# A change to a kernel

A Trainium2 kernel in raw Bass. Each change is traced through the code before it is run; then its result is given, and at the end why.

## The inputs

From the reference program:

~~~python
D_MODEL = 1024
BATCH = 1
SEQ = 256
DEPTH = 2
CHUNK = 64
N_MEM = 256
NORM_EPS = 1e-6
NEG_BIG = -1e30
GATE_CLIP = 60.0
MIX_WIDTH = D_MODEL
POOL_WIDTH = MIX_WIDTH // 2
POOL_WINDOWS = (2, 4, 8, 16)
POOL_GROUPS = len(POOL_WINDOWS)
POOL_GROUP_DIM = POOL_WIDTH // POOL_GROUPS
REC_WIDTH = MIX_WIDTH - POOL_WIDTH
REC_EXPAND = 128
REC_HEADS = REC_WIDTH // REC_EXPAND
REC_HEAD_DIM = REC_WIDTH // REC_HEADS
ATT_HEADS = 16
ATT_HEAD_DIM = MIX_WIDTH // ATT_HEADS
BAND_CHUNKS = 8
BAND = (BAND_CHUNKS + 1) * CHUNK
REL_CLIP = 256
MEM_HEADS = 4
MEM_HEAD_DIM = D_MODEL // MEM_HEADS
FF_DIM = 4 * D_MODEL
N_EVEN = (DEPTH + 1) // 2
N_ODD = DEPTH // 2
N_A_LAYERS = DEPTH // 2
N_B_LAYERS = DEPTH - N_A_LAYERS
HEAD_DIM = 64
SB_HEADS = D_MODEL // HEAD_DIM
SWA_Q_HEADS = D_MODEL // HEAD_DIM
SWA_KV_HEADS = 4
SWA_GROUP = SWA_Q_HEADS // SWA_KV_HEADS
WINDOW = 128
Q_BLOCK = 128
D_FF = 2816
ROPE_THETA = 10000.0
RMS_EPS = 1e-6
FFN_RES_SCALE = 0.5
def setup_inputs(seed=0):
    out = dict(first_inputs(seed))
    for name, value in second_inputs(seed + 1).items():
        if name != "x":
            out[name + "_2"] = value
    return out
def setup_inputs(seed=0):
    import zlib
    import numpy as np
    out = dict(_drawn_inputs(seed))
    spreads = {}
    factors = {'rec_out_gain': 2.774,
     'rel_bias': 4.163,
     'ffn1_norm_2': 8.0,
     'mix_norm_2': 8.0,
     'ffn2_norm_2': 8.0,
     'kv_norm_2': 8.0,
     'swa_sinks_2': 200.0,
     'final_norm_2': 23.749}
    for name, (base, spread) in spreads.items():
        noise = np.random.default_rng([zlib.crc32(name.encode()), seed]).standard_normal(out[name].shape)
        drawn = base * np.exp(spread * noise) if base else spread * noise
        out[name] = __import__('jax').numpy.asarray(drawn.astype(out[name].dtype))
    for name, factor in factors.items():
        out[name] = (out[name] * factor).astype(out[name].dtype)
    return out
~~~

## The kernel

This version passes the check below. Parts that the changes do not touch are left out, as marked.

~~~python
from contextlib import ExitStack
import numpy as np
import concourse.bass as bass
from concourse import mybir
P = 128
S = 256
TB = S // P
D = 1024
KT = D // P
CH = 256
RAW = 3
RING = 3
# ... lines 13 to 15 left out
LOWEST = -3e38
REL = 256
# ... lines 18 to 24 left out
PAIRS = 8
HALVED = 2
PARTS = ("v0", "v1", "q0", "k0", "q1", "k1", "q2", "k2", "q3", "k3", "v2", "v3")
SCORES_BEHIND = {4: 0, 5: 1, 6: 2, 7: 3, 8: 4, 9: 5, 10: 6, 11: 7}
TURNS_BEHIND = {5: 0, 6: 1, 7: 2, 8: 3, 9: 4, 10: 5, 11: 6, 12: 7}
# ... lines 30 to 33 left out
        self.chunk, self.copied, self.added = chunk, copied, added
        self.hid, self.hid_hi, self.up, self.head, self.ctx, self.rot, self.front, self.summed = hid, hid_hi, up, head, ctx, rot, front, summed
def constants():
# ... lines 37 to 63 left out
    swa = []
    for b in range(TB):
        qq = q[b][:, None]
        kk = tok[None, :]
        seen = slice(0, (b + 1) * P)
        swa.append(np.where((qq - kk >= 0) & (qq - kk < 128), 0.0, NEG)[:, seen])
    t["swa"] = np.concatenate(swa, 1)
    t["strict"] = (i[:, None] < i[None, :])
    half = 32
    freq = np.float32(10000.0) ** (-np.arange(half, dtype=np.float32) / np.float32(half))
    ang = tok.astype(np.float32)[None, :] * freq[:, None].astype(np.float32)
    t["cos"] = np.tile(np.cos(ang), (4, 1))
    t["sin"] = np.tile(np.sin(ang), (4, 1))
    turn = np.zeros((P, P))
    for d in range(P):
        if d % 64 < half:
            turn[d + half, d] = -1.0
# ... lines 81 to 88 stand in the diff
def build(nc, a, out):
    f32 = mybir.dt.float32
# ... lines 91 to 99 left out
    def sem(name):
        return ctx.enter_context(nc.semaphore(name))
    with ctx:
# ... lines 103 to 113 left out
        ident = sb("ident", [P, P])
        zeros = sb("zeros", [P, 512], bf16)
# ... lines 116 to 120 left out
        Y = ctx.enter_context(nc.psum_tensor("Y", [P, 4, 512], f32))
        C = ctx.enter_context(nc.psum_tensor("C", [P, 4, 512], f32))
        used = [0]
        def room(cols, start=None):
            at = used[0] if start is None else start
            used[0] = at + cols
            assert used[0] <= 15872
            return arena[:, at:at + cols]
        def tiles(ap, n):
            return ap.rearrange("p (a b) -> p a b", a=n)
# ... lines 131 to 146 left out
        pool_w = tiles(room(4 * P), 4)
# ... lines 148 to 154 left out
        first_row, first_ones = scores[0:1, 0:D], scores[0:1, D:D + P]
        room(0, 0)
# ... lines 157 to 164 stand in the diff
        pr = [pr_all[:, i * 2 * S:(i + 1) * 2 * S] for i in range(3)]
        pT = [pT_all[:, i * 2 * S:(i + 1) * 2 * S] for i in range(3)]
        mask = room(SEEN)
        a_stat = tiles(room(5 * 32), 5)
        sinks = room(32)
# ... lines 170 to 176 stand in the diff
        rounded = mem_hl.rearrange("p a b c -> p (a b c)")
        keep_h, keep_l = ([tiles(rounded[:, (2 * k + i) * 2 * SEEN:(2 * k + i + 1) * 2 * SEEN], 2) for i in range(2)] for k in range(2))
        suffix_r, minus_r = (rounded[:, 8 * SEEN + k * P:8 * SEEN + (k + 1) * P] for k in range(2))
# ... lines 180 to 186 stand in the diff
        loaded = [sem(f"loaded{i}") for i in range(RAW)]
        hi_split = sem("hi_split")
# ... lines 189 to 197 left out
        x_ready = sem("x_ready")
# ... lines 199 to 218 left out
        stick_in, swa_in = sem("stick_in"), sem("swa_in")
# ... lines 220 to 235 left out
        scores_scaled = sem("scores_scaled")
        scores_max = sem("scores_max")
        probs_ready = sem("probs_ready")
        probs_scaled = sem("probs_scaled")
        probs_turned = sem("probs_turned")
        probs_copied = sem("probs_copied")
        probs_used = sem("probs_used")
# ... lines 243 to 249 stand in the diff
        fold_exp = sem("fold_exp")
        soft_ready = sem("soft_ready")
# ... lines 252 to 256 left out
        def weight(name, l):
            return a[name] if l is None else a[name][l]
        def col(name, l, c, off=0):
            first = c * CH + off
            return weight(name, l).rearrange("(k p) n -> p k n", p=P)[:, :, bass.ds(first, CH)]
        def wide_col(name, l, c):
            part, first = c % 2 * 512, c // 2 * 512
            return weight(name, l)[part:part + 512, first:first + 512].rearrange("(k p) n -> p k n", p=P)
        def source(spec):
            name, l, c, kind, _ = spec
            return wide_col(name, l, c) if kind == "W" else col(name, l, c)
        def row(name, l, r, off=0):
# ... lines 269 to 298 left out
        net = [("norm", "at"), ("even_cols", even_cols, even_to), ("even",), ("rows", "w_out_ab", 0),
# ... lines 300 to 318 left out
        N_REL, N_GLU = FF // CH, DFF // CH
# ... lines 320 to 346 left out
        before, so_far = [], dict(norm=0, rms=0, xn=0, turned=0, x=0, y=0, chunk=0, copied=0, hid=0,
                                  hid_hi=0, up=0, head=0, ctx=0, rot=0, front=0, summed=0, added=0)
# ... lines 349 to 353 left out
        att_added = [at.added for s, at in before if s[0] == "att"]
# ... lines 355 to 357 left out
        for s, at in before:
            if s[0] in ("post", "meanwhile"):
                gain_done.append((x_ready, at.x + TB))
            if s[0] in ("norm", "even_cols", "meanwhile"):
                gain_done.append((xn_ready, 2 * (at.xn + TB)))
        def behind_post(at):
# ... lines 364 to 369 stand in the diff
            return C[:, h % 4, :]
        def halves_of(pair):
# ... lines 372 to 391 left out
        def qkv_half(j, i, kind):
            to, parts, size = qkv_to[j][:, i, :], [Y[:, i, k * S:(k + 1) * S] for k in range(2)], 64 ** -0.5 if PARTS[j][0] == "q" else 1.0
# ... lines 394 to 405 left out
        def _(sp):
# ... lines 407 to 418 left out
            for s, at in before:
# ... lines 420 to 441 left out
                elif s[0] == "relu_ff":
                    l, end = s[1], n + 2 * N_REL - 1
# ... lines 444 to 450 left out
                elif s[0] == "swiglu":
                    wi, wo, l, end = s[1] + "_w_in_2", s[1] + "_w_out_2", s[2], n + 3 * N_GLU - 1
# ... lines 453 to 461 left out
                elif s == ("norm", "out"):
                    for b in range(TB):
                        for i in range(2):
                            sp.wait_ge(xn_ready, 2 * (at.xn + b) + i + 1)
                            part = slice(i * 512, (i + 1) * 512)
# ... lines 467 to 469 left out
        def _(pool):
            for i, factor in enumerate((1, 4, -4)):
                nc.gpsimd.memset(eps[:, i:i + 1], factor * EPS)
# ... lines 473 to 482 stand in the diff
            for s, at in before:
# ... lines 484 to 500 left out
                        pool.dma_start(to, src).then_inc(even_in, 16)
# ... lines 502 to 513 stand in the diff
                        nc.gpsimd.memset(tiles(bias[i], 2)[64:P, :, 192:S], NEG).then_inc(bias_masked, 1)
                    table = a["rel_reversed"]
                    def load_bias(p):
                        if p >= 2:
                            pool.wait_ge(scores_scaled, at.head + 2 * p - 2)
                        to = tiles(bias[p % 2], 2)
                        first = 2 * p * (2 * REL + 1) + REL - S + 1
                        for q, keys in ((0, S), (64, 192)):
                            src = bass.AP(table.tensor, first + q, [[1, 64], [2 * REL + 1, 2], [1, keys]])
                            pool.dma_start(to[q:q + 64, :, 0:keys], src).then_inc(bias_in[p % 2], 16)
                    load_bias(0)
                    load_bias(1)
# ... lines 526 to 532 stand in the diff
                        pool.dma_start(to, src).then_inc(stick_in, 16)
                    pool.wait_ge(stick_in, 48)
                    nc.gpsimd.tensor_scalar(unseen_b[:], mask[:, 0:P], -1.0, -NEG, ALU.add, ALU.mult).then_inc(unseen_ready, 1)
                    nc.gpsimd.tensor_copy(ident_b[:], ident[:]).then_inc(unseen_ready, 1)
        @block.scalar
        def _(act):
            seq = [0]
            def again(ins):
                seq[0] += 1
                ins.then_inc(act_seq, 1)
                act.wait_ge(act_seq, seq[0])
            def exp_and_ln():
                nc.scalar.preload_act_table_set("natural_log_exp_and_others")
            def hi(n, t=None):
# ... lines 547 to 552 left out
                nc.scalar.activation(w_hi[:, n % RING, :], raw[:, n % RAW, :], ACT.Copy).then_inc(hi_split, 1)
            def hi_front(n):
                act.wait_ge(half_in[n], 16)
                nc.scalar.activation(w_hi[:, n, 0:1024], raw[:, n, 0:1024], ACT.Copy).then_inc(half_hi, 1)
            def hi_back(n):
                act.wait_ge(loaded[n], 16)
                nc.scalar.activation(w_hi[:, n, 1024:2048], raw[:, n, 1024:2048], ACT.Copy).then_inc(hi_split, 1)
            def guess(src, b, at, shift=0):
                j = 2 * at.rms + b
                nc.scalar.activation(xn[:, b, :], src, ACT.Square, accum_out=stat[:, 0, j:j + 1]).then_inc(squared, 1)
# ... lines 563 to 566 left out
                nc.scalar.activation(stat[:, 2, j:j + 1], stat[:, 1, j:j + 1], ACT.Exp, scale=-0.5).then_inc(guessed, 1)
            def norm_guess(to, at, behind_rows=False):
                for b in range(TB):
# ... lines 570 to 575 left out
                    else:
                        act.wait_ge(x_ready, at.x - 1 + b)
                    guess(mem_x[:, b, :] if to == "mem" else x[:, b, :], b, at)
            def norm_hi(to, at, banks, blocks=range(TB)):
                for b in blocks:
                    for h in range(2):
                        act.wait_ge(xt_ready, at.turned + 2 * b + h + 1)
                        nc.scalar.activation((mem_h if to == "mem" else at_h)[:, 4 * h:4 * h + 4, b * P:(b + 1) * P],
                                             tiles(banks[:, 2 * b + h, :], 4), ACT.Copy).then_inc(at_hi, 1)
            def x_guess(b, at, shift=0):
                act.wait_ge(x_ready, at.x - 1 + b)
                guess(x[:, b, :], b, at, shift)
            def y_guess(b, at, shift=0):
                if b == 0:
                    act.wait_ge(y_ready, at.y)
# ... lines 591 to 605 stand in the diff
                if late:
                    hi(then.chunk - 2 + AHEAD)
# ... lines 608 to 634 left out
            def copied(i, specs, to, at):
                if specs[i][3] == "W":
                    if to[i] is not None:
                        first = (i - 1) % 4
                        act.wait_ge(chunk_done, at.chunk + i + 1)
                        nc.scalar.activation(to[i], C[:, first:first + 2, :], ACT.Copy).then_inc(cols_copied, 2)
# ... lines 641 to 648 left out
            def part_copied(i, kind, at):
# ... lines 650 to 658 left out
                else:
                    act.wait_ge(chunk_done, at.chunk + i + 1)
                    to, parts, size = qkv_half(i, 1, kind)
                    nc.scalar.activation(to, parts[0], ACT.Copy, scale=size).then_inc(half_copied, 1)
            def first_half_copied(i, kind, at):
                act.wait_ge(half_done, first_halves(at) + i - 1)
                to, parts, size = qkv_half(i, 0, kind)
# ... lines 666 to 757 left out
            def contexts(i, at, kind):
                if kind == "stick":
                    act.wait_ge(weights_used, 2 * i + 2)
                else:
                    act.wait_ge(probs_used, at.head + (i + 1 if kind == "mem" else 2 * i + 2))
                if kind == "mem":
                    nc.scalar.activation(at_h[:, 2 * i:2 * i + 2, :], tiles(ctx_bank(kind, i), 2), ACT.Copy).then_inc(ctx_hi, 1)
                elif kind == "band":
                    nc.scalar.activation(tiles(att_pair(0, i), 2), backwards(att_bank(i)), ACT.Copy).then_inc(ctx_hi, 1)
                else:
                    nc.scalar.activation(att_pair(0, i), att_bank(i), ACT.Copy).then_inc(ctx_hi, 1)
# ... lines 769 to 775 stand in the diff
                        j = 2 * i + b
                        last = nc.scalar.activation(pr[i % 3][:, b * S:(b + 1) * S], mem_bank(i)[:, b * S:(b + 1) * S], ACT.Exp,
                                                    bias=a_stat[:, 0, j:j + 1], scale=0.0625, accum_out=a_stat[:, 1, j:j + 1])
                    last.then_inc(probs_ready, 1)
                def mem_out(k):
                    act.wait_ge(probs_turned, h0 + k + 1)
                    if k >= 2:
                        act.wait_ge(probs_used, h0 + k - 1)
                    nc.scalar.activation(pT[k % 2], turn_bank(k), ACT.Copy).then_inc(probs_copied, 1)
# ... lines 785 to 801 left out
                mem_out(3)
                contexts(2, at, "mem")
# ... lines 804 to 820 stand in the diff
                def query(c):
                    act.wait_ge(chunk_done, n + c + 1)
                    if c < 2:
                        nc.scalar.activation(to[c], key_banks(c)[:, :, 0:S], ACT.Copy).then_inc(half_copied, 1)
                    else:
                        nc.scalar.activation(to[c], tiles(part_bank(c), 2), ACT.Copy).then_inc(cols_copied, 1)
# ... lines 827 to 830 left out
                exps("swa", 0, at)
                hi(n + 4)
                exps("swa", 1, at)
                query(2)
                exps("swa", 2, at)
                hi(n + 5)
                exps("swa", 3, at)
                query(3)
                contexts(0, at, "swa")
                exps("swa", 4, at)
# ... lines 841 to 843 left out
                exps("swa", 5, at)
                contexts(3, at, "swa")
                exps("swa", 6, at)
                exps("swa", 7, at)
# ... lines 848 to 853 left out
            def softplus(p):
                for h in (2 * p, 2 * p + 1):
                    act.wait_ge(folded, h + 1)
                    nc.scalar.activation(band_sc[h % 4], band_sc[h % 4], ACT.Exp, scale=-1.0).then_inc(fold_exp, 1)
# ... lines 858 to 888 left out
                            exps("band", SCORES_BEHIND[j - 1], at)
# ... lines 890 to 895 left out
            def even_cols_(specs, to, at):
                f = f_t.rearrange(flat)
                for i in range(len(specs)):
# ... lines 899 to 923 left out
                    elif i == 8:
# ... lines 925 to 931 left out
                        for g in range(4):
                            last = nc.scalar.activation(hid_pairs[0][:, g, :], Y[:, 2 + g // 2, g % 2 * S:(g % 2 + 1) * S], ACT.Copy,
                                                        scale=pscale[:, g:g + 1])
                        last.then_inc(mix_hi, 1)
            def even(at):
                act.wait_ge(decays_ready, 1)
                nc.scalar.activation(f_h, tiles(f_t.rearrange(flat), 4), ACT.Copy).then_inc(decays_hi, 1)
                for l in range(1 + len(LEVELS)):
# ... lines 940 to 942 left out
                    bank = 2 * (l % 2)
# ... lines 944 to 947 left out
                    nc.scalar.activation(to, sums, ACT.Exp).then_inc(level_exp, 1)
# ... lines 949 to 955 left out
                nc.scalar.activation(h_stat[:, 2, :], h_stat[:, 1, :], ACT.Exp, scale=-0.5).then_inc(rec_guessed, 1)
                hi(at.chunk + 1 + AHEAD)
                for b in range(TB):
                    act.wait_ge(rec_turned, b + 1)
                    nc.scalar.activation(at_h[:, 4:8, b * P:(b + 1) * P], tiles(C[:, b, :], 4), ACT.Copy).then_inc(rec_hi, 1)
            act.wait_ge(setup, 1)
            exp_and_ln()
            for i, (s, at) in enumerate(before):
                behind = net[i - 2 if net[i - 1][0] == "add" else i - 1][0] in ("rows", "att", "swa", "relu_ff", "swiglu")
                if s == ("norm", "same") or s[0] == "post" and net[i + 1] == ("norm", "ahead"):
                    continue
# ... lines 967 to 973 stand in the diff
                    post(at, behind)
# ... lines 975 to 980 left out
                elif s[0] == "rows":
                    rows(at, 2 if s[1] == "w_out_ab" else 0, 2 if net[i + 1][0] == "post" else 3)
# ... lines 983 to 996 left out
        def _(dve):
            V = nc.vector
            seq = [0]
            def again(ins):
                seq[0] += 1
                ins.then_inc(dve_seq, 1)
                dve.wait_ge(dve_seq, seq[0])
            def lo(n, t=None):
                if n >= N_CHUNKS:
                    return
                dve.wait_ge(hi_split, n + 1 if t is None else t * 6 + (n + 1))
# ... lines 1008 to 1100 left out
            def add_ahead(factor, at, then, doubled):
                add(factor, at, [0])
                norm_scale("at", then, [0], 0, 2)
                add(factor, at, [1])
                norm_lo("at", then, C, [0])
                if doubled:
                    lo_part(then.chunk - 1 + AHEAD, 0)
                    norm_scale("at", then, [1], 0, 2)
                    norm_lo("at", then, C, [1])
                    lo_part(then.chunk - 1 + AHEAD, 1).then_inc(lo_split, 1)
                    return
                lo_part(then.chunk - 1 + AHEAD, 0)
                norm_scale("at", then, [1], 0, 2)
                lo_part(then.chunk - 1 + AHEAD, 1).then_inc(lo_split, 1)
                norm_lo("at", then, C, [1])
# ... lines 1116 to 1129 left out
            def add(factor, at, blocks=range(TB)):
# ... lines 1131 to 1140 left out
            def added(i, to, at):
                dve.wait_ge(half_copied, at.added + i + 1)
                V.tensor_tensor(to[i], two_banks(i)[:, :, S:2 * S], to[i], ALU.add).then_inc(cols_added, 1)
            def part_added(i, k, kind, at):
                dve.wait_ge(half_copied, at.added + 2 * (i - 2) + k + 1)
                to, parts, size = qkv_half(i, k, kind)
# ... lines 1147 to 1240 left out
            def mem_att(at):
                n, h0 = at.chunk, at.head
                def mem_max(i):
                    two = slice(2 * i, 2 * i + 2)
                    dve.wait_ge(scores_ready, h0 + i + 1)
                    if i >= 2:
                        dve.wait_ge(probs_ready, h0 + i - 1)
                    V.reduce_max(a_stat[:, 4, two], tiles(mem_bank(i), 2), X).then_inc(scores_scaled, 1)
                    dve.wait_ge(scores_scaled, h0 + i + 1)
                    V.tensor_scalar(a_stat[:, 0, two], a_stat[:, 4, two], -0.0625, None, ALU.mult).then_inc(scores_max, 1)
                def mem_shares(k):
                    two = slice(2 * k, 2 * k + 2)
                    dve.wait_ge(probs_ready, h0 + k + 1)
# ... lines 1254 to 1269 left out
                added(3, q_to, at)
# ... lines 1271 to 1274 left out
                for i in range(4):
                    contexts(i, at, "mem")
# ... lines 1277 to 1283 stand in the diff
                    dve.wait_ge(scores_ready, h0 + h + 1)
                    if h >= 4:
# ... lines 1286 to 1311 stand in the diff
                    dve.wait_ge(probs_turned, at.head + h + 1)
                    if h >= 4:
                        dve.wait_ge(probs_used, at.head + h - 3)
                    V.tensor_copy(head_pT[h % 4], C[:, 2 + h % 2, 0:SEEN]).then_inc(probs_copied, 1)
            def swa(at):
                n, bank = at.chunk, lambda h: C[:, h % 2, :]
                def query_added(c):
                    dve.wait_ge(half_copied, at.added + c + 1)
                    V.tensor_tensor(q_to[c], key_banks(c)[:, :, S:2 * S], q_to[c], ALU.add).then_inc(cols_added, 1)
                lo(n + 2)
                query_added(0)
                rope_(qT, 0, at.rot, 0)
                query_added(1)
                dve.wait_ge(sink_ready, 1)
                maxima("swa", 0, at, bank)
# ... lines 1327 to 1361 stand in the diff
                probs_out(7, at)
                lo(n + 7)
# ... lines 1364 to 1366 left out
            def fold(p):
                for h in (2 * p, 2 * p + 1):
                    dve.wait_ge(z_ready, h + 1)
                    V.tensor_scalar(band_sc[h % 4].bitcast(i32), stick_bank(h)[:, 0:SEEN].bitcast(i32), 0x7FFFFFFF, None,
                                    ALU.bitwise_and).then_inc(folded, 1)
            def keeps(p):
                for h in (2 * p, 2 * p + 1):
                    dve.wait_ge(soft_ready, h + 1)
                    V.scalar_tensor_tensor(pair_pr[p % 3][:, h % 2, :], stick_bank(h)[:, 0:SEEN], 0.0, band_sc[h % 4],
                                           ALU.max, ALU.add).then_inc(keep_ready, 1)
# ... lines 1377 to 1383 left out
            def att(kind, at):
                if kind == "band":
                    dve.wait_ge(bias_masked, 2)
                for j in range(15):
# ... lines 1388 to 1392 left out
                    if p is not None:
                        if kind == "band":
                            maxima("band", p, at, lambda h: C[:, h % 2, :])
                        else:
                            fold(p)
                    if kind == "band" and j - 1 in TURNS_BEHIND:
                        probs_out(TURNS_BEHIND[j - 1], at)
                    for k in CONTEXTS_BEHIND.get(j - 1, ()) if j != 12 else ():
# ... lines 1401 to 1407 stand in the diff
                    if 2 <= j <= 9:
                        part_added(j, 0, kind, at)
                    if j == 11 and kind == "band":
                        contexts(4, at, kind)
                    lo(at.chunk + j + AHEAD)
            def rope_(t, c, done, bank=None):
                turned_to = Y[:, c if bank is None else bank, :]
                cos, sin = (rope[:, i:i + 1, :].broadcast_to([P, 2, S]) for i in range(2))
                dve.wait_ge(turned, done + c + 1)
                if c >= 1:
                    dve.wait_ge(rotated, done + c)
                V.tensor_tensor(tiles(rot[0], 2), halves(t, c), cos, ALU.mult)
                again(V.tensor_tensor(tiles(rot[1], 2), tiles(turned_to, 2), sin, ALU.mult))
                V.tensor_tensor(halves(t, c), tiles(rot[0], 2), tiles(rot[1], 2), ALU.add).then_inc(rotated, 1)
            def key_added(to, at):
# ... lines 1423 to 1429 stand in the diff
                norm_scale("same", at)
# ... lines 1431 to 1434 left out
            def even_cols_(n, at):
                f = f_t.rearrange(flat)
                by_block = lambda t: t[:, None, :].broadcast_to([P, TB, 512])
                for i in range(n):
# ... lines 1439 to 1456 left out
                    elif i == 5:
                        dve.wait_ge(even_in, 16 * 7)
                        by_head = g_t.rearrange("p b (h d) -> p (b h) d", h=4)
                        V.tensor_tensor(by_head, by_head, og[:, None, :].broadcast_to([P, 8, P]), ALU.mult).then_inc(gated, 1)
# ... lines 1461 to 1464 left out
                    elif i == 7:
                        V.tensor_tensor(tiles(xn[:, 0, :], 2), tiles(exp_f, 2), by_block(lb), ALU.mult).then_inc(lb_scaled, 1)
# ... lines 1467 to 1478 left out
            def even(at):
                dve.wait_ge(decays_hi, 1)
                V.tensor_tensor(f_l, tiles(f_t.rearrange(flat), 4), f_h.bitcast(f32), ALU.subtract).then_inc(decays_lo, 1)
                for l in range(2 + len(LEVELS)):
# ... lines 1483 to 1497 left out
                    if l >= 1:
                        dve.wait_ge(level_score, l + 1)
                        bank = 2 * (l % 2)
# ... lines 1501 to 1564 left out
        def _(pe):
            mm = nc.tensor.matmul
# ... lines 1567 to 1814 left out
            def relu_ff(at, same):
# ... lines 1816 to 1818 left out
                def down(j, t=None, blocks=range(TB), parts=range(2)):
                    end = j == N_REL - 1
# ... lines 1821 to 1860 left out
            def swiglu(at, same):
# ... lines 1862 to 1871 left out
                def down(j, t=None, blocks=range(TB), parts=range(2)):
                    pe.wait_ge(hid_lo, at.hid + j + 1 if t is None else t * 2 + (at.hid + j + 1))
                    end = j == N_GLU - 1
# ... lines 1875 to 1908 left out
            def mem_att(specs, at):
                h0 = at.head
# ... lines 1911 to 1919 left out
                def mem_turn(k):
                    pe.wait_ge(probs_scaled, h0 + k + 1)
                    pe.wait_ge(cols_added, at.added + 3)
                    if k >= 2:
                        pe.wait_ge(probs_copied, h0 + k - 1)
# ... lines 1925 to 1927 left out
                def mem_context(k):
                    pe.wait_ge(probs_copied, h0 + k + 1)
                    for half in range(2):
                        for kb in range(2):
                            first = k * S + half * P
# ... lines 1933 to 1953 left out
            def scores(kind, p, at, bank):
                for b, (first, end) in enumerate(SEEN_BLOCKS):
                    for h in (2 * p, 2 * p + 1):
                        keys = half_of(kT, h) if kind == "band" else kdup[64 * (h % 2):64 * (h % 2) + 64, h // 4, :]
                        last = mm(bank(h)[:, first:end], half_of(qT, h)[:, b * P:(b + 1) * P], keys[:, 0:end - first],
# ... lines 1959 to 1972 stand in the diff
                    for h in (2 * p, 2 * p + 1):
                        last = mm(to[64 * (h % 2):64 * (h % 2) + 64, kb * P:S], vt[:, kb, value(h) * 64:value(h) * 64 + 64],
# ... lines 1975 to 1977 left out
            def swa(at):
                n = at.chunk
                split = at.turned - 4
                def query(c, half):
                    if half == 0:
                        pe.wait_ge(rotated, at.rot + c - 1)
                    col_chunk(n + c, "T", at_h, at_l, part_bank(c), some=[half])
                def turn(c):
                    if c < 2:
                        pe.wait_ge(cols_added, at.added + c + 1)
                    else:
                        pe.wait_ge(cols_copied, at.copied + c - 1)
# ... lines 1990 to 1995 stand in the diff
                def pair_context(p):
                    pe.wait_ge(probs_copied, at.head + 2 * p + 2)
                    if p in (5, 6):
                        pe.wait_ge(scores_scaled, at.head + 2 * PAIRS)
# ... lines 2000 to 2002 left out
                def part_rows(r, b):
                    if r == 0:
                        if b == 0:
                            pe.wait_ge(rotated, at.rot + 4)
                        else:
                            pe.wait_ge(ctx_lo, at.ctx + 5)
# ... lines 2009 to 2019 stand in the diff
                two_lo(n, at_hl, key_banks(0))
# ... lines 2021 to 2086 left out
            def att(kind, specs, at):
# ... lines 2088 to 2092 left out
                for j in range(14):
# ... lines 2094 to 2113 left out
                    for p in CONTEXTS_BEHIND.get(j, ()):
                        pe.wait_ge(cols_copied, c0 + p // 2 + 1)
                        pe.wait_ge(weights_ready if kind == "stick" else probs_copied, (0 if kind == "stick" else at.head) + 2 * p + 2)
                        if p in (5, 6):
                            pe.wait_ge(weights_ready if kind == "stick" else scores_scaled, 14 if kind == "stick" else at.head + 16)
# ... lines 2119 to 2121 left out
                    if j in SCORES_BEHIND:
# ... lines 2123 to 2126 left out
                        else:
                            if p >= 1:
                                pe.wait_ge(scores_scaled, at.head + 2 * p)
                            scores("band", p, at, lambda h: C[:, h % 2, :])
                    if j in TURNS_BEHIND:
# ... lines 2132 to 2138 stand in the diff
            def rope_(t, c, bank):
# ... lines 2140 to 2146 stand in the diff
                front_part(n, at_h, at_l, 0, Y[:, 0, :], split, (0, 2, 1))
                pe.wait_ge(x_ready, at.x)
# ... lines 2149 to 2151 left out
                front_part(n, at_h, at_l, 1, Y[:, 0, :], split, (0, 1, 2)).then_inc(chunk_done, 1)
                two_block(n + 1, at_hl, key_banks(1), 1, split)
# ... lines 2154 to 2165 stand in the diff
                    if i == 3:
                        pe.wait_ge(cols_copied, at.copied + 1)
# ... lines 2168 to 2190 left out
            def even(at):
# ... lines 2192 to 2203 left out
                for l in range(2 + len(LEVELS)):
# ... lines 2205 to 2231 left out
                    if l >= 1:
# ... lines 2233 to 2236 left out
                        bank = 2 * (l % 2)
# ... lines 2238 to 2245 left out
                for b in range(TB):
                    for h in range(4):
                        head = slice(h * P, (h + 1) * P)
# ... lines 2249 to 2319 left out
~~~

## The check

Each version is built for the chip and then run in the instruction-level simulator with its race detector on. The run must end, and the outputs must be finite and agree with the reference within bounds. A version can fail by a data race, a semaphore race, a deadlock, NaN or inf, wrong values, a read of memory that it has not written, or a refusal by the build. The simulator fills memory that was never written with NaN and refuses most reads of bytes that still belong to an earlier tile. The race detector takes semaphore waits and drains, with what follows from them, as order. Queue order serves between TensorE's matmuls and transposes, except in the row-tile case below; on another engine it does not order a compute instruction's write after an earlier compute instruction's read, whatever the distance. It also counts as data races, when nothing orders them, two engines on one PSUM bank and 32-partition quadrant, reads included; two matmuls from different row tiles of one tiling mode into one bank and quadrant; and two Pool instructions in which different Q7 cores both read or both write the same 16 partitions, the cores being counted from each operand's start partition. A wait on an engine's compute instruction covers its earlier compute instructions. Most reads of SBUF or PSUM bytes last written under another tensor's name are refused, padding included.

## Change 1, to the kernel above

~~~diff
--- before.py
+++ after.py
@@ -81,8 +81,6 @@
         else:
             turn[d - half, d] = 1.0
     t["turn"] = turn
-    t["low"] = np.concatenate([np.eye(64), np.zeros((64, 64))], 0) @ np.concatenate([np.eye(64), np.eye(64)], 1)
-    t["high"] = np.concatenate([np.zeros((64, 64)), np.eye(64)], 0) @ np.concatenate([np.eye(64), np.eye(64)], 1)
     t["suffix"] = -1.0 * (i[:, None] >= i[None, :])
     t["minus"] = -np.ones((P, P))
     return {k: np.ascontiguousarray(v, dtype=np.float32) for k, v in t.items()}
@@ -157,8 +155,9 @@
         qT, kT = (tiles(room(8 * S), 8) for _ in range(2))
         vt = tiles(room(TB * D), TB)
         SEEN = 3 * P
+        SINKED = SEEN + 2
         front = room(2 * SEEN + 4 * S)
-        pr_all = room(3 * 2 * SEEN)
+        pr_all = room(3 * 2 * SINKED)
         pT_all = room(3 * 2 * S)
         bias = [front[:, 2 * SEEN + i * 2 * S:2 * SEEN + (i + 1) * 2 * S] for i in range(2)]
         sc = [front[:, i * SEEN:(i + 1) * SEEN] for i in range(2)]
@@ -170,7 +169,7 @@
         suffix_c, minus_c = (room(P) for _ in range(2))
         rope_at = used[0]
         rope = tiles(room(2 * S), 2)
-        turn_c, low_c, high_c = (room(P) for _ in range(3))
+        turn_c = room(P)
         rot = [room(2 * S) for _ in range(2)]
         kdup = tiles(room(4 * S), 4)
         mem_kT = tiles(room(8 * S, rope_at), 8)
@@ -180,7 +179,9 @@
         pair_pr = [tiles(pr_all[:, i * 2 * SEEN:(i + 1) * 2 * SEEN], 2) for i in range(3)]
         head_pT = [pT_all[:, i * SEEN:(i + 1) * SEEN] for i in range(4)]
         band_sc = sc + [room(SEEN) for _ in range(2)]
-        swa_sc = sc + [front[:, i * SEEN:(i + 1) * SEEN] for i in (2, 3)]
+        swa_sc = [front[:, i * SINKED:(i + 1) * SINKED] for i in range(4)]
+        swa_pr = [tiles(pr_all[:, i * 2 * SINKED:(i + 1) * 2 * SINKED], 2) for i in range(3)]
+        sink_cols = [tiles(front[:, i * 2 * SINKED:(i + 1) * 2 * SINKED], 2)[:, :, P:SINKED:P + P + 1] for i in range(2)]
         relu = [front[:, i * 2 * S:(i + 1) * 2 * S] for i in range(3)]
         full = pr
         total = pT
@@ -243,7 +244,7 @@
         sink_ready = sem("sink_ready")
         ctx_hi, ctx_lo = sem("ctx_hi"), sem("ctx_lo")
         turned, rotated = sem("turned"), sem("rotated")
-        kdup_ready, kdup_copied = sem("kdup_ready"), sem("kdup_copied")
+        kdup_in, sinks_put = sem("kdup_in"), sem("sinks_put")
         unseen_ready = sem("unseen_ready")
         z_ready = sem("z_ready")
         folded = sem("folded")
@@ -364,6 +365,9 @@
             return Counts(at.norm + 1, at.rms + 1, at.xn, at.turned, at.x + 2, at.y, at.chunk, at.copied, at.hid,
                           at.hid_hi, at.up, at.head, at.ctx, at.rot, at.front, at.summed, at.added)
         SEEN_BLOCKS = ((0, P), (P, SEEN))
+        def mem_heads(at):
+            return 0 if at.head == 0 else 4
+        SINKED_BLOCKS = ((0, P), (P + 1, SEEN + 1))
         def backwards(ap):
             return ap.rearrange("p (a b) -> p a b", b=P)[:, :, ::-1]
         def stick_bank(h):
@@ -473,10 +477,10 @@
             nc.gpsimd.memset(zeros[:], 0.0).then_inc(setup, 1)
             nc.gpsimd.memset(first_ones, 1.0).then_inc(first_ones_set, 1)
             pool.dma_start(ident[:], a["ident"]).then_inc(ident_in, 16)
-            def scale(k, share_no):
+            def scale(k, share_no, probs, blocks):
                 pool.wait_ge(shares_ready, share_no)
-                for b, (first, end) in enumerate(SEEN_BLOCKS):
-                    p = pair_pr[k % 3][:, :, first:end]
+                for b, (first, end) in enumerate(blocks):
+                    p = probs[k % 3][:, :, first:end]
                     share = a_stat[:, 2, 4 * k + b:4 * k + 4:2][:, :, None].broadcast_to([P, 2, end - first])
                     last = nc.gpsimd.tensor_tensor(p, p, share, ALU.mult)
                 last.then_inc(probs_scaled, 2)
@@ -502,12 +506,27 @@
                 elif s[0] == "kv_cols":
                     pool.wait_ge(x_ready, at.x)
                     for to, src in ((rope[:, 0, :], a["cos"]), (rope[:, 1, :], a["sin"]), (turn_c, a["turn"]),
-                                    (low_c, a["low"]), (high_c, a["high"]), (mask, a["swa"]),
+                                    (mask, a["swa"]),
                                     (sinks[:, 0:16], a["swa_sinks_2"][0].partition_broadcast(P))):
                         pool.dma_start(to, src).then_inc(swa_in, 16)
                 elif s[0] == "swa":
+                    pool.wait_ge(rotated, at.rot)
+                    for row in range(2):
+                        for odd in range(2):
+                            pool.dma_start(kdup[64 * row:64 * row + 64, odd:4:2, :], kT[64 * odd:64 * odd + 64, 0:2, :]).then_inc(kdup_in, 16)
+                    pool.wait_ge(sink_ready, 1)
+                    pool.wait_ge(x_ready, at.x)
+                    def put_sinks(p):
+                        if p >= 2:
+                            pool.wait_ge(probs_ready, at.head + 2 * p - 2)
+                        by_block = sinks[:, 16 + 2 * p:18 + 2 * p][:, :, None].broadcast_to([P, 2, 2])
+                        nc.gpsimd.tensor_copy(sink_cols[p % 2], by_block).then_inc(sinks_put, 1)
+                    put_sinks(0)
+                    put_sinks(1)
                     for k in range(PAIRS):
-                        scale(k, PAIRS + k + 1)
+                        if k + 2 < PAIRS:
+                            put_sinks(k + 2)
+                        scale(k, PAIRS + k + 1, swa_pr, SINKED_BLOCKS)
                 elif s[0] == "att" and s[1] == "band":
                     pool.wait_ge(x_ready, at.x)
                     for i in range(2):
@@ -526,7 +545,7 @@
                     for k in range(PAIRS):
                         if k + 2 < PAIRS:
                             load_bias(k + 2)
-                        scale(k, k + 1)
+                        scale(k, k + 1, pair_pr, SEEN_BLOCKS)
                 elif s[0] == "att":
                     pool.wait_ge(x_ready, at.x)
                     for to, src in ((mask[:, 0:P], a["strict"]), (suffix_c, a["suffix"]), (minus_c, a["minus"])):
@@ -591,15 +610,11 @@
                 else:
                     act.wait_ge(chunk_done, at.chunk)
                 guess(Y[:, 2 * b:2 * b + 2, :], b, at, shift)
-            def add_ahead(then, doubled):
+            def add_ahead(then):
                 x_guess(0, then)
                 hi(then.chunk - 1 + AHEAD)
                 norm_hi("at", then, C, [0])
                 x_guess(1, then)
-                if doubled:
-                    act.wait_ge(kdup_ready, 1)
-                    nc.scalar.activation(kdup, C[:, 2:4, :].rearrange("p a (b c) -> p (a b) c", b=2), ACT.Copy) \
-                        .then_inc(kdup_copied, 1)
                 norm_hi("at", then, C, [1])
             def post_ahead(at, then, banks, late):
                 y_guess(0, at)
@@ -769,7 +784,7 @@
             def mem_att(specs, to, at):
                 n, h0 = at.chunk, at.head
                 def mem_exps(i):
-                    act.wait_ge(scores_max, h0 + i + 1)
+                    act.wait_ge(scores_max, mem_heads(at) + i + 1)
                     if i >= 3:
                         act.wait_ge(probs_turned, h0 + i - 2)
                     for b in range(TB):
@@ -804,17 +819,17 @@
                 contexts(3, at, "mem")
             def exps(kind, p, at):
                 h0 = at.head
-                seen = band_sc if kind == "band" else swa_sc
+                seen, probs = (band_sc, pair_pr) if kind == "band" else (swa_sc, swa_pr)
                 if p >= 3:
                     act.wait_ge(probs_turned, h0 + 2 * p - 4)
-                act.wait_ge(scores_max, h0 + 2 * p + 2)
+                if kind == "swa":
+                    act.wait_ge(sinks_put, p + 1)
                 for h in (2 * p, 2 * p + 1):
-                    for b, (first, end) in enumerate(SEEN_BLOCKS):
+                    act.wait_ge(scores_scaled, h0 + h + 1)
+                    for b, (first, end) in enumerate(SEEN_BLOCKS if kind == "band" else ((0, P + 1), (P + 1, SINKED))):
                         j = 2 * h + b
-                        last = nc.scalar.activation(pair_pr[p % 3][:, h % 2, first:end], seen[h % 4][:, first:end], ACT.Exp,
+                        last = nc.scalar.activation(probs[p % 3][:, h % 2, first:end], seen[h % 4][:, first:end], ACT.Exp, scale=-1.0,
                                                     bias=a_stat[:, 0, j:j + 1], accum_out=a_stat[:, 1, j:j + 1])
-                    if kind == "swa" and h % 2 == 1:
-                        last = nc.scalar.activation(a_stat[:, 3, 4 * p:4 * p + 4], a_stat[:, 3, 4 * p:4 * p + 4], ACT.Exp)
                     last.then_inc(probs_ready, 1)
             def swa(to, at):
                 n = at.chunk
@@ -967,7 +982,7 @@
                 elif s == ("norm", "ahead") and net[i - 1][0] == "post":
                     post_ahead(before[i - 1][1], at, Y if net[i + 1][0] == "relu_ff" else C, net[i - 2][0] == "rows")
                 elif s == ("norm", "ahead"):
-                    add_ahead(at, net[i + 1][0] == "swa")
+                    add_ahead(at)
                 elif s[0] == "norm":
                     norm(s[1], at, behind)
                 elif s[0] == "post":
@@ -1277,7 +1292,6 @@
             def maxima(kind, p, at, bank):
                 h0 = at.head
                 seen = band_sc if kind == "band" else swa_sc
-                four = slice(4 * p, 4 * p + 4)
                 if kind == "band":
                     dve.wait_ge(bias_in[p % 2], 32 * (p // 2 + 1))
                 for h in (2 * p, 2 * p + 1):
@@ -1286,26 +1300,18 @@
                         dve.wait_ge(probs_ready, h0 + h - 3)
                     for b, (first, end) in enumerate(SEEN_BLOCKS):
                         if kind == "band":
-                            added, size = bias[p % 2][:, h % 2 * S + (1 - b) * P:h % 2 * S + S], 1.0
+                            added, size, least = bias[p % 2][:, h % 2 * S + (1 - b) * P:h % 2 * S + S], -1.0, -LOWEST
+                            to = seen[h % 4][:, first:end]
                         else:
-                            added, size = mask[:, first:end], 0.125
+                            added, size, least = mask[:, first:end], -0.125, sinks[:, 16 + h:17 + h]
+                            to = seen[h % 4][:, first + b:end + b]
                         ins = V.tensor_tensor_reduce(
-                            out=seen[h % 4][:, first:end], in0=bank(h)[:, first:end], in1=added, scale=size,
-                            scalar=LOWEST, op0=ALU.add, op1=ALU.max, accum_out=a_stat[:, 4, 2 * h + b:2 * h + b + 1])
+                            out=to, in0=bank(h)[:, first:end], in1=added, scale=size,
+                            scalar=least, op0=ALU.add, op1=ALU.min, accum_out=a_stat[:, 0, 2 * h + b:2 * h + b + 1])
                     ins.then_inc(scores_scaled, 1)
-                dve.wait_ge(scores_scaled, h0 + 2 * p + 2)
-                if kind == "swa":
-                    sink = [sinks[:, k + 2 * p:k + 2 * p + 2][:, :, None].broadcast_to([P, 2, 2]) for k in (0, 16)]
-                    m = tiles(a_stat[:, 0, four], 2)
-                    again(V.scalar_tensor_tensor(m, tiles(a_stat[:, 4, four], 2), -1.0, sink[1], ALU.mult, ALU.min))
-                    V.tensor_tensor(tiles(a_stat[:, 3, four], 2), m, sink[0], ALU.add).then_inc(scores_max, 2)
-                else:
-                    V.tensor_scalar(a_stat[:, 0, four], a_stat[:, 4, four], -1.0, None, ALU.mult).then_inc(scores_max, 2)
-            def shares(kind, p, at):
+            def shares(p, at):
                 four = slice(4 * p, 4 * p + 4)
                 dve.wait_ge(probs_ready, at.head + 2 * p + 2)
-                if kind == "swa":
-                    again(V.tensor_tensor(a_stat[:, 1, four], a_stat[:, 1, four], a_stat[:, 3, four], ALU.add))
                 V.reciprocal(a_stat[:, 2, four], a_stat[:, 1, four]).then_inc(shares_ready, 1)
             def probs_out(p, at):
                 for h in (2 * p, 2 * p + 1):
@@ -1327,35 +1333,35 @@
                 lo(n + 3)
                 rope_(qT, 1, at.rot, 1)
                 maxima("swa", 1, at, bank)
-                shares("swa", 0, at)
+                shares(0, at)
                 maxima("swa", 2, at, bank)
-                shares("swa", 1, at)
+                shares(1, at)
                 lo(n + 4)
                 probs_out(0, at)
                 maxima("swa", 3, at, bank)
-                shares("swa", 2, at)
+                shares(2, at)
                 rope_(qT, 2, at.rot, 0)
                 probs_out(1, at)
-                shares("swa", 3, at)
+                shares(3, at)
                 contexts(0, at, "swa")
                 maxima("swa", 4, at, bank)
                 probs_out(2, at)
                 rope_(qT, 3, at.rot, 1)
                 contexts(1, at, "swa")
                 lo(n + 5)
-                shares("swa", 4, at)
+                shares(4, at)
                 maxima("swa", 5, at, bank)
                 contexts(2, at, "swa")
                 probs_out(3, at)
                 maxima("swa", 6, at, bank)
                 contexts(3, at, "swa")
-                shares("swa", 5, at)
+                shares(5, at)
                 probs_out(4, at)
                 maxima("swa", 7, at, bank)
-                shares("swa", 6, at)
+                shares(6, at)
                 probs_out(5, at)
                 contexts(4, at, "swa")
-                shares("swa", 7, at)
+                shares(7, at)
                 contexts(5, at, "swa")
                 probs_out(6, at)
                 lo(n + 6)
@@ -1401,7 +1407,7 @@
                         contexts(k, at, kind)
                     if p is not None:
                         if kind == "band":
-                            shares("band", p, at)
+                            shares(p, at)
                         else:
                             keeps(p)
                             keeps_lo(p)
@@ -1423,7 +1429,7 @@
                 dve.wait_ge(half_copied, at.added + 1)
                 V.tensor_tensor(to, key_banks(1)[:, :, S:2 * S], to, ALU.add).then_inc(cols_added, 1)
             def rope_keys(at):
-                dve.wait_ge(swa_in, 16 * 7)
+                dve.wait_ge(swa_in, 16 * 5)
                 V.tensor_scalar(sinks[:, 16:32], sinks[:, 0:16], -1.0, None, ALU.mult).then_inc(sink_ready, 1)
                 rope_(kT, 0, at.rot - 1, 2)
             def kv_cols_(at):
@@ -1959,14 +1965,15 @@
                                   start=True, stop=True)
                         if b == 1:
                             last.then_inc(scores_ready, 1)
-            def turns(p, at):
+            def turns(p, at, probs=swa_pr):
                 for h in (2 * p, 2 * p + 1):
                     pe.wait_ge(probs_scaled, at.head + h + 1)
                     if h >= 2:
                         pe.wait_ge(probs_copied, at.head + h - 1)
                     for k in range(3):
+                        first = k * P + (k > 0 and probs is swa_pr)
                         last = nc.tensor.transpose(C[:, 2 + h % 2, k * P:(k + 1) * P],
-                                                   pair_pr[p % 3][:, h % 2, k * P:(k + 1) * P], ident[:])
+                                                   probs[p % 3][:, h % 2, first:first + P], ident[:])
                     last.then_inc(probs_turned, 1)
             def context(p, to, value, used):
                 for kb in range(2):
@@ -1990,6 +1997,8 @@
                     rope_(qT, c, c % 2)
                 def pair_scores(p):
                     pe.wait_ge(rotated, at.rot + p // 2 + 1)
+                    if p == 0:
+                        pe.wait_ge(kdup_in, 64)
                     if p >= 1:
                         pe.wait_ge(scores_scaled, at.head + 2 * p)
                     scores("swa", p, at, lambda h: C[:, h % 2, :])
@@ -2009,11 +2018,9 @@
                     pe.wait_ge(ctx_lo, at.ctx + 2 * r + 2)
                     row_chunk(n + 4 + r, [att_pair(0, 2 * r + k) for k in range(2)], [att_pair(1, 2 * r + k) for k in range(2)],
                               r == 0, r == 3, blocks=[b])
-                double(at)
                 two_block(n, at_hl, key_banks(0), 0, split)
                 pe.wait_ge(x_ready, at.x)
                 two_block(n + 1, at_hl, key_banks(1), 0, split, [0])
-                pe.wait_ge(kdup_copied, 1)
                 turn_block(1, at.xn, C)
                 two_block(n + 1, at_hl, key_banks(1), 0, split, [1])
                 two_block(n, at_hl, key_banks(0), 1, split)
@@ -2132,7 +2139,7 @@
                         if kind == "stick":
                             suffixes(TURNS_BEHIND[j])
                         else:
-                            turns(TURNS_BEHIND[j], at)
+                            turns(TURNS_BEHIND[j], at, pair_pr)
                 for b in range(TB):
                     for r in (2, 3):
                         att_rows(r, [b])
@@ -2140,7 +2147,7 @@
                 mm(Y[:, bank, :], turn_c, halves(t, c), start=True, stop=True).then_inc(turned, 1)
             def rope_keys(at):
                 pe.wait_ge(cols_added, at.added)
-                pe.wait_ge(swa_in, 16 * 7)
+                pe.wait_ge(swa_in, 16 * 5)
                 rope_(kT, 0, 2)
             def kv_cols_(at):
                 n, split = at.chunk, at.turned - 4
@@ -2154,12 +2161,6 @@
                 two_lo(n + 1, at_hl, key_banks(1), [0])
                 norm(at, C)
                 two_lo(n + 1, at_hl, key_banks(1), [1])
-            def double(at):
-                pe.wait_ge(rotated, at.rot)
-                for h in range(4):
-                    last = mm(C[:, 2 + h // 2, h % 2 * S:(h % 2 + 1) * S], low_c if h % 2 == 0 else high_c, kT[:, h // 2, :],
-                              start=True, stop=True)
-                last.then_inc(kdup_ready, 1)
             def even_cols_(specs, at):
                 for i in range(len(specs)):
                     cols(specs, at, [i])
~~~

### Trace

1. Hunks in order.
 - Constants `low` and `high` go.
 - `SINKED = 386`; `pr_all` grows from 2304 to 2316 columns.
 - `low_c` and `high_c` go; `rot` and `kdup` move down 256 columns.
 - `swa_sc`, `swa_pr` and `sink_cols` are new views of `front` and `pr_all`.
 - `kdup_in` and `sinks_put` replace `kdup_ready` and `kdup_copied`.
 - `mem_heads` and `SINKED_BLOCKS` are new.
 - Pool: `scale` takes views; five loads on `swa_in`; four kdup DMAs; `put_sinks`.
 - ACT: the kdup copy leaves `add_ahead`; `mem_exps` changes its wait; `exps` waits per head on `scores_scaled` and uses scale -1.
 - DVE: `maxima` reduces negated scores with min straight into `a_stat[:,0]`; `shares` loses the sink add.
 - PE: `turns` takes a view; `pair_scores` waits for `kdup_in`; `double` and two waits go.

2. Space. `pr_all` adds 12 columns and two rooms of 128 leave. `mem_kT` restarts at `rope_at`, so what follows it moves by only 12 columns. `kdup` lay at `rope_at`+1920..2944 and now lies at +1664..2688. `front` has 2*384+4*256 = 1792 columns; four swa tiles need 4*386 = 1544. `swa_pr` ends at 2316, exactly the room.

3. Do the columns agree? `maxima` writes block 0 to 0..127 and block 1 to `first + b:end + b` = 129..384. `P:SINKED:P + P + 1` picks 128 and 385. ACT reads (0,129) and (129,386). The scale blocks are (0,128) and (129,385). `turns` starts at 0, 129 and 257, ending at 384. `sink_cols[p % 2]` covers tiles 2(p%2) and 2(p%2)+1, matching `h % 4`. `sinks[:, 16+2p:18+2p]` broadcasts over blocks, head axis first. All consistent; no unwritten column is read.

4. Sign algebra. Is the scale applied after the add? In swa, out = -0.125*(s+mask), so a masked key becomes hugely positive, ignored by min and exp(-out+m) = 0. The initial value is -sink, so m = min(-max, -sink). The sink column holds -sink and gives exp(sink+m), which joins the sum. In band, out = -(s+bias), starting at 3e38. This needs scale over the whole sum; an order of in0*scale+in1 would flip mask and bias. The old 0.125 with a 0/NEG mask cannot tell the two apart, and the Trainium skill does not say. The printed lines contain nothing against the reading that makes the arithmetic right. This stays as residual risk.

5. Operand legality. in0 is PSUM and in1 SBUF, one PSUM tensor input as required; out and accumulator are fp32 in SBUF. `scalar=sinks[:, 16+h:17+h]` is a `[P,1]` fp32 pointer scalar, a form the Trainium skill's Vector page allows for scalar operands. Every SBUF operand starts at partition 0, so no quadrant mismatch arises.

6. Does ACT see both `a_stat` columns of a head? `ins.then_inc(scores_scaled, 1)` sits on block 1's instruction, and a wait covers earlier ones of that engine. Head 0 waits h0+1, head 15 waits h0+16. Score-tile reuse: `maxima` for h=4 waits `probs_ready` h0+1, head 0's exps; for h=15 it waits h0+12, head 11. Closed.

7. Sink writes. For p=2 Pool waits `probs_ready` h0+2, pair 0 finished; for p=7, h0+12, pair 5. ACT waits `sinks_put` p+1 before pair p. DVE writes the tiles concurrently but never columns 128 or 385, so no bytes are shared. The first two puts wait `sink_ready` 1, which covers DVE's negation of `sinks`, and `x_ready` at.x, after the preceding layer's sums have been added, so earlier users of `front` are finished. The Pool copies start at partition 0 for both operands, so each core keeps its own partitions.

8. Can that loop deadlock? Iteration k=0 puts pair 2 after exps(0), then scales pair 0. k=1 waits exps(1), puts pair 3, scales pair 1. ACT's exps(3) needs `probs_turned` h0+2, from scale 0 already issued, plus `sinks_put` 4 from k=1. Near the end, put(7) in k=5 waits for exps(5); exps(5) needs pair 2 turned and put(5) from k=3. No cycle. k=6 and 7 only scale.

9. kdup. For odd=0, `kdup[.., 0:4:2]` (heads 0, 2) takes `kT[0:64, 0:2]`; for odd=1, heads 1, 3 take `kT[64:128, 0:2]`; both destination halves are filled. Old `low_c` gave kT[m%64], the same values. Partitions change only through dim 0. Source: `pool.wait_ge(rotated, at.rot)`, the value the old `double` used. Four DMAs share a semaphore, but PE waits for the full 64, so all have landed. The copies follow the rotation whose tables went into this region after kv_cols's `x_ready`; earlier overlay users are behind it.

10. What leaves with `double`? Its `rotated` wait and `kdup_copied`. Question: may `turn_block(1, at.xn, C)` overwrite C[2:4] while still read? Only `double`'s product was read there late, and it is gone. PE still has `x_ready` at.x, after both adds, and the turn needs the block's scaled xn, which DVE gives after its older reads. The key rotation reads Y[:,2]; could `two_block` hit it unordered? The bank map and the call site of `rope_keys` are left out. The printed `x_ready` wait precedes `key_banks(1)`, and it covers DVE work issued before the add.

11. `swa_in`: cos, sin, turn, mask, sinks = 5, and both waits ask 16*5. Nothing printed still loads `low` or `high`.

12. `scores_max` now rises only in `mem_att`, four per call. `mem_heads` gives 0 at head 0, else 4. With two layers the second memory attention follows four earlier increments: first wait 5, last 8. `scores_scaled` still counts every head, so at.head offsets stand.

13. Reuse of `pr_all`: exps(3) waits for pair 0's turns, which follow its scaling. Sink columns there are only rewritten by ACT after that same wait. Band and stick keep `pair_pr`, and band passes it to `turns`, so `probs is swa_pr` is false there and the step stays 128.

14. Weighing. No certain fault appears. The riskiest new access is Pool's write of `sink_cols` beside DVE's score writes and ACT's reads, closed by `probs_ready` 2p-2 and `act.wait_ge(sinks_put, p + 1)`. What remains is the scale order of the reduce (wrong values if reversed) and the removed `rotated` wait over unseen Y banks (a race if exposed). The forecast is that the version passes.

Verdict before the run: it passes the check (chance of passing: 80 in 100).

### Result

The version passed the check. It also gave the right result on a Trainium2 chip.

## Why change 1 passed

A near version deadlocked:

~~~text
DeadlockException: Deadlock detected!
simulate(): machine quiescent with 21 timeline(s) still parked — deadlock:
  core 0 I-1623: parked on SemWait { wait: SyncWait { sync_type: semaphore, id: 189, ant_name: Some("scores_max"), wait_mode: sem_ge_imm, wait_value: Some(21), wait_reg: None }, receive_overhead_ns: 8 }
  core 0 I-243: parked on SemWait { wait: SyncWait { sync_type: semaphore, id: 104, ant_name: Some("lo_split"), wait_mode: sem_ge_imm, wait_value: Some(92), wait_reg: None }, receive_overhead_ns: 0 }
[cut]
~~~

From that version to this one:

~~~diff
--- before.py
+++ after.py
@@ -366,4 +366,6 @@
                           at.hid_hi, at.up, at.head, at.ctx, at.rot, at.front, at.summed, at.added)
         SEEN_BLOCKS = ((0, P), (P, SEEN))
+        def mem_heads(at):
+            return 0 if at.head == 0 else 4
         SINKED_BLOCKS = ((0, P), (P + 1, SEEN + 1))
         def backwards(ap):
@@ -514,4 +516,5 @@
                             pool.dma_start(kdup[64 * row:64 * row + 64, odd:4:2, :], kT[64 * odd:64 * odd + 64, 0:2, :]).then_inc(kdup_in, 16)
                     pool.wait_ge(sink_ready, 1)
+                    pool.wait_ge(x_ready, at.x)
                     def put_sinks(p):
                         if p >= 2:
@@ -782,5 +785,5 @@
                 n, h0 = at.chunk, at.head
                 def mem_exps(i):
-                    act.wait_ge(scores_max, h0 + i + 1)
+                    act.wait_ge(scores_max, mem_heads(at) + i + 1)
                     if i >= 3:
                         act.wait_ge(probs_turned, h0 + i - 2)
~~~

The easiest break was `scores_max`. The change deletes both `.then_inc(scores_max, 2)` lines from `maxima`, so band and sliding-window heads no longer raise it. Of the printed increments only `mem_max` remains, one per head and four per memory attention, while `at.head` still advances by 16 over the band attention, as the wait value in the message shows.

The near version kept `act.wait_ge(scores_max, h0 + i + 1)`. Its message shows a wait for 21, which is h0 = 20 with i = 0: four memory heads plus sixteen others. Before that phase the semaphore holds 4, and the second memory attention could bring it only to 8, so ACT parks. The `lo_split` wait for 92 is likely a consequence.

Here the wait is `mem_heads(at) + i + 1`: 1 to 4 in the first memory attention, 5 to 8 in the second, exactly what `mem_max` supplies. DVE's own waits in `mem_max` use `scores_scaled`, which every head still raises, so their `h0` offsets remain right.

The deciding rule comes from the code: a wait value must count only increments that still exist. The message confirms it. The near run stopped in deadlock, so it says nothing about the `x_ready` wait that also differs; that part is not run.

The trace in hindsight. The forecast was right. Step 12 decided it: it found that only `mem_att` still raises `scores_max`, four per call, and that the second call waits for 5 to 8. Recounted, no step that bears on the result is false; the 256 columns of step 1 hold relative to `rope_at`, which itself moves up by 12, so `rot` and `kdup` move down by 244 in all. Step 4 left open whether the reduce scales after its add; the pass settles that for the simulator and the chip run supports it, since the negated scale would otherwise flip mask and bias. Step 10 rested on the left-out bank map and call site of `rope_keys`; the race detector's pass settles that doubt for the simulator. Step 12 took the two memory attentions from the depth, the list of steps being mostly left out; the near message's 21 fits it. Step 14 ranked the `sink_cols` write above this count as the riskiest place, though the near run failed on the count.

To carry over. When a change removes some of the increments of a semaphore that several phases share, recount every remaining wait whose offset comes from a shared head counter, above all in the second call of the phase that still raises it.
